# A change to a kernel

A Trainium2 kernel in raw Bass. Each change is traced through the code before it is run; then its result is given, and at the end why.

## The inputs

From the reference program:

~~~python
D_MODEL = 1024
BATCH = 1
SEQ = 256
DEPTH = 1
N_MEM = 256
MEM_HEADS = 4
MEM_HEAD_DIM = 128
MEM_WIDTH = MEM_HEADS * MEM_HEAD_DIM
GDN_HEADS = 4
GDN_HEAD_DIM = 128
GDN_WIDTH = GDN_HEADS * GDN_HEAD_DIM
GDN_CONV = 4
GDN_CHUNK = 64
CONV_WIDTH = 512
SHORT_CONV = 3
N_BRANCH = 3
N_EXPERTS = 32
TOP_K = 4
D_FF_EXPERT = 1024
SWIGLU_LIMIT = 7.0
SWIGLU_ALPHA = 1.702
MOE_BLOCK = 256
LN_EPS = 1e-5
RMS_EPS = 1e-6
DEEPNORM_ALPHA = (2 * DEPTH) ** 0.25
DEEPNORM_BETA = (8 * DEPTH) ** -0.25
IN_SPLIT_SIZES = (3 * GDN_WIDTH, GDN_HEADS, GDN_HEADS, GDN_WIDTH,
                  CONV_WIDTH, CONV_WIDTH, CONV_WIDTH, MEM_WIDTH, N_BRANCH * D_MODEL)
D_IN_PROJ = 3 * GDN_WIDTH + 2 * GDN_HEADS + GDN_WIDTH + 3 * CONV_WIDTH + MEM_WIDTH + N_BRANCH * D_MODEL
kernel_name = 'hybrid_gdn_shortconv_memxattn_moe_deepnorm'
_drawn_inputs = setup_inputs
def setup_inputs(seed: int = 0) -> dict:
    key = jax.random.key(seed)
    ks = jax.random.split(key, 24)
    f32 = jnp.float32
    L = DEPTH
    def nrm(k, shape, scale):
        return jax.random.normal(k, shape, f32) * scale
    dt = jnp.exp(jax.random.uniform(ks[7], (L, GDN_HEADS), f32, float(np.log(1e-3)), float(np.log(1e-1))))
    return {
        'x': nrm(ks[0], (BATCH, SEQ, D_MODEL), 1.0),
        'mem': nrm(ks[1], (BATCH, N_MEM, D_MODEL), 1.0),
        'ln0_g': 1.0 + nrm(ks[2], (D_MODEL,), 0.02),
        'ln0_b': nrm(ks[3], (D_MODEL,), 0.02),
        'w_in': nrm(ks[4], (L, D_MODEL, D_IN_PROJ), D_MODEL ** -0.5),
        'conv_qkv': nrm(ks[5], (L, GDN_CONV, 3 * GDN_WIDTH), GDN_CONV ** -0.5),
        'conv_mix': nrm(ks[6], (L, SHORT_CONV, CONV_WIDTH), SHORT_CONV ** -0.5),
        'a_log': jnp.log(jax.random.uniform(ks[8], (L, GDN_HEADS), f32, 1.0, 16.0)),
        'dt_bias': dt + jnp.log(-jnp.expm1(-dt)),
        'gdn_norm': 1.0 + nrm(ks[9], (L, GDN_HEAD_DIM), 0.02),
        'w_mem_kv': nrm(ks[10], (L, D_MODEL, 2 * MEM_WIDTH), D_MODEL ** -0.5),
        'w_br': nrm(ks[11], (L, N_BRANCH, GDN_WIDTH, D_MODEL), GDN_WIDTH ** -0.5),
        'w_o': nrm(ks[12], (L, D_MODEL, D_MODEL), DEEPNORM_BETA * D_MODEL ** -0.5),
        'ln1_g': 1.0 + nrm(ks[13], (L, D_MODEL), 0.02),
        'ln1_b': nrm(ks[14], (L, D_MODEL), 0.02),
        'w_router': nrm(ks[15], (L, D_MODEL, N_EXPERTS), D_MODEL ** -0.5),
        'b_router': nrm(ks[16], (L, N_EXPERTS), 0.01),
        'w_gate_up': nrm(ks[17], (L, N_EXPERTS, D_MODEL, 2 * D_FF_EXPERT), D_MODEL ** -0.5),
        'b_gate_up': nrm(ks[18], (L, N_EXPERTS, 2 * D_FF_EXPERT), 0.01),
        'w_down': nrm(ks[19], (L, N_EXPERTS, D_FF_EXPERT, D_MODEL), DEEPNORM_BETA * D_FF_EXPERT ** -0.5),
        'b_down': nrm(ks[20], (L, N_EXPERTS, D_MODEL), 0.01),
        'ln2_g': 1.0 + nrm(ks[21], (L, D_MODEL), 0.02),
        'ln2_b': nrm(ks[22], (L, D_MODEL), 0.02),
    }
def setup_inputs(seed=0):
    import zlib
    import numpy as np
    out = dict(_drawn_inputs(seed))
    spreads = {}
    factors = {'gdn_norm': 4.293,
     'b_router': 2.933,
     'b_gate_up': 8.0,
     'b_down': 8.0,
     'ln2_g': 2.751,
     'ln2_b': 2.828}
    for name, (base, spread) in spreads.items():
        noise = np.random.default_rng([zlib.crc32(name.encode()), seed]).standard_normal(out[name].shape)
        drawn = base * np.exp(spread * noise) if base else spread * noise
        out[name] = __import__('jax').numpy.asarray(drawn.astype(out[name].dtype))
    for name, factor in factors.items():
        out[name] = (out[name] * factor).astype(out[name].dtype)
    return out
~~~

## The kernel

This version passes the check below. Parts that the changes do not touch are left out, as marked.

~~~python
from contextlib import ExitStack
import concourse.bass as bass
from concourse import mybir
F32 = mybir.dt.float32
F32R = mybir.dt.float32r
I32 = mybir.dt.int32
U32 = mybir.dt.uint32
BF16 = mybir.dt.bfloat16
ALU = mybir.AluOpType
ACT = mybir.ActivationFunctionType
AX = mybir.AxisListType
P = 128
D = 1024
T = 256
NT = T // P
KD = D // P
H = 4
DH = 128
W = H * DH
NMEM = 256
CHUNK = 64
NPB = NT * H
LEVELS = 6
NE = 32
TOPK = 4
FF = 1024
CAP = 64
EXTRA = T * TOPK // CAP
ITEMS = NE + EXTRA + 1
SLOT = 4096
RAW = 3
PIECE = SLOT // 4
SPLITS = 3
EC = 6
RING = 10
ROUND = 5
ROUNDS = (NE - 2) // ROUND
TABLES = NE - 5
assert ROUND * EC % RING == 0 and ROUNDS * ROUND == NE - 2
LN_EPS = 1e-5
RMS_EPS = 1e-6
ALPHA = 2 ** 0.25
LIMIT = 7.0
SWIGLU_ALPHA = 1.702
NOT_HERE = 1000.0
BIG = 1e30
C_QKV, C_AB = 0, 3 * W
C_Z = C_AB + 2 * H
C_XC, C_GB, C_GC, C_QM = C_Z + W, C_Z + 2 * W, C_Z + 3 * W, C_Z + 4 * W
C_GL = C_Z + 5 * W
MIXER_SLOTS = (
# ... lines 52 to 55 left out
    + [("wo", 0), ("wo", W)]
)
N_MIX = len(MIXER_SLOTS)
GDN_STEPS = (
    ["scalars", "decay", "norms", "lengths", "scores", "tokens"]
    + ["lx0"] + [f"{half}{n}" for n in range(1, LEVELS) for half in ("lx", "xlx")]
    + ["kcum"]
    + [f"{half}{n}" for n in range(T // CHUNK) for half in ("vnew", "state")]
    + ["olen", "onorm"]
)
def mixer_schedule():
    order = [("memT", n) for n in range(3)] + [("prep", 0), ("memT", 3), ("prep", 1), ("prep", 2), ("ln", 0, 0)]
    order += [("km", 0), ("ln", 0, 1), ("km", 1), ("km", 2), ("km", 3)]
    order += [("hT", t, j) for t in range(NT) for j in range(2)] + [("ab", 0), ("abT", 0), ("log decay",)]
    order += [("vm", n) for n in range(NT)]
    order += [("g", "scalars"), ("qkv", 0), ("qkv", 1), ("g", "decay"), ("qkv", 2)]
    order += [("qkv", n) for n in range(3, 12)]
    g = [s for s in GDN_STEPS if s not in ("scalars", "decay", "olen", "onorm")]
    long = [(kind, n) for kind in ("z", "xc", "gc", "gb", "qm") for n in range(4)]
    order += [long.pop(0) for _ in range(2)]
    for unit in long:
        order += [unit]
        if unit not in (("xc", 0), ("xc", 2)):
            order += [("g", g.pop(0))]
        if unit[0] == "qm":
            order += [("score", unit[1])] + ([("soft", unit[1] - 1)] if unit[1] else [])
    order += [("soft", H - 1)]
    attention = [("pT", 0), ("pT", 1), ("ym", 0), ("pT", 2), ("ym", 1), ("pT", 3), ("ym", 2), ("ym", 3)]
    for n in range(KD):
        order += [("gate", 2, n)]
        order += [attention.pop(0)]
        order += [("g", s) for s in g[:2 if len(g) > KD - n else 1]]
        g = g[2 if len(g) > KD - n else 1:]
    assert not g and not attention
    for b in (2, 1, 0):
        order += [("gate", b, n) for n in range(KD)] if b < 2 else []
        for n in range(KD):
            order += [("br", b, n)]
            if b == 0:
                order += [("sum hi", n)] + ([("sum", n - 1)] if n else [])
            if b == 2:
                order += {0: [("g", "olen")], 3: [("g", "onorm")]}.get(n, [])
        order += [("sum", KD - 1)] if b == 0 else []
        order += [("ya", 0)] if b == 2 else []
    for n in range(2):
        order += [("wo", n, t) for t in range(NT)]
    order += [("ln", 1, t) for t in range(NT)]
    order += [("x1T", t, j) for t in range(NT) for j in range(2)] + [("logits", t) for t in range(NT)]
    order += [("rank", 0)]
    assert SPLITS == 3
    out, q = [], 0
    uses = {}
    for s in order:
        n = {"km": 1, "qkv": 1, "z": 1, "xc": 1, "gc": 1, "gb": 1, "qm": 1, "gate": 1}.get(s[0], 0)
        if s[0] == "br":
            n = s[2] % 2
            uses[s] = [q]
        if s[0] in ("vm", "wo"):
            n = 4 * (s[-1] == 0)
        if n:
            uses[s] = list(range(q, q + n))
            out += [("prep", m + SPLITS) for m in uses[s] if m + SPLITS < 4 * N_MIX]
            q += n
        out.append(s)
    assert q == 4 * N_MIX
    return out, uses
SCHEDULE, PIECES_OF = mixer_schedule()
NOT_UNITS = ("g", "prep", "ln", "ya", "sum hi", "sum", "soft", "log decay")
UNITS = [s for s in SCHEDULE if s[0] not in NOT_UNITS]
BANKS = 3
def hybrid_layer(nc, x, mem, ln0_g, ln0_b, w_in, conv_qkv, conv_mix, a_log, dt_bias, gdn_norm,
                 w_mem_kv, w_br, w_o, ln1_g, ln1_b, w_router, b_router, w_gate_up, b_gate_up,
                 w_down, b_down, ln2_g, ln2_b, out):
    with ExitStack() as ctx:
        def sb(name, shape, dt=F32, scope=ctx):
            return scope.enter_context(nc.sbuf_tensor(name, shape, dt))
        def sem(name):
            return ctx.enter_context(nc.semaphore(name))
        ROW_MIX = 4 * 3 * H
        ROW_NORM = ROW_MIX + 3 * H
        ROW_G = ROW_NORM + 1
        ROW_B, N_ROWS = ROW_G + KD, ROW_G + 2 * KD
        ps = [ctx.enter_context(nc.psum_tensor(f"bank{n}", [P, 512], F32)) for n in range(8)]
        class Space:
            def __init__(self, tensor, size):
                self.tensor, self.size, self.used = tensor, size, 0
            def at(self, start, *shape):
                n = 1
                for k in shape:
                    n *= k
                assert start + n <= self.size, (start + n, self.size)
                a = self.tensor[:, start:start + n]
                if len(shape) == 2:
                    a = a.rearrange("p (a b) -> p a b", b=shape[1])
                return a
            def new(self, *shape):
                a, n = self.at(self.used, *shape), 1
                for k in shape:
                    n *= k
                self.used += n
                return a
# ... lines 157 to 159 left out
        br_bc = sb("br_bc", [P, NE])
        ident = sb("ident", [P, P])
        ones = sb("ones", [P, P])
        block_upper = sb("block_upper", [P, P])
# ... lines 164 to 166 left out
        before = sb("before", [P, P])
        level_mask = sb("level_mask", [P, LEVELS, P], BF16)
        small_rows = sb("small_rows", [N_ROWS, P])
        small_cols = sb("small_cols", [P, N_ROWS])
        w_ab_hi = sb("w_ab_hi", [P, KD, 2 * H], F32R)
        w_ab_lo = sb("w_ab_lo", [P, KD, 2 * H], F32R)
# ... lines 173 to 188 left out
        early = ExitStack()
        EARLY = 22000
        e = Space(sb("early", [P, EARLY], scope=early), EARLY)
        R = 1024
        o_pad = e.used; qkv_pad = e.new(12, T + 3)
        squares = e.at(o_pad, 2 * H, T)
        T1, LTs = e.at(o_pad, NPB, P), [e.at(o_pad + R, NPB, P), e.at(o_pad + 2 * R, NPB, P)]
        nkcT, o_tok = e.at(o_pad, H, T), e.at(o_pad + R, NT, W)
        o_qkv = e.used; qkvT = e.new(12, T)
        blocks = e.at(o_qkv, LEVELS + 1, P)
        qT, kT, vT = qkvT[:, 0:H, :], qkvT[:, H:2 * H, :], qkvT[:, 2 * H:3 * H, :]
        kbe, vbeta = e.at(o_qkv + R, NPB, P), e.at(o_qkv + 2 * R, NPB, P)
        o_eb = e.used; expg = e.new(NPB, P)
        state, vnew = e.at(o_eb, H, DH), e.at(o_eb + W, H, DH)
        LT = e.new(NPB, P)
        kend = e.new(NPB, P)
# ... lines 205 to 207 left out
        decayT_o = e.used; decayT = e.new(NPB, P)
        yaT = e.at(decayT_o, H, T)
        o_gb = e.used; gb, xc = e.new(H, T), e.new(H, T)
        first_gates = e.at(o_gb, KD, T)
        upad_o = e.used; upad = e.new(H, T + 2)
        pT = e.at(upad_o, H, T)
        DEAD = e.used
        o_x = e.used; X, XT = e.new(NPB, P), e.new(NPB, P)
        lnp0 = e.at(o_x, 2, D)
        merged = e.at(o_x, KD, T)
        o_mem = e.used; mem_tok = e.new(NT, D)
        probs = e.at(o_mem, H, 2 * T).rearrange("p h (t m) -> p h t m", t=NT)
        gates = e.at(o_mem, KD, T)
        GATED = e.used
        act_hi, act_lo = (sb(n, [P, KD, T], F32R, early) for n in ("act_hi", "act_lo"))
        src_hi, src_lo = (sb(n, [P, KD, T], F32R, early) for n in ("src_hi", "src_lo"))
        w_ab, ab_rows = e.at(o_qkv + R, KD, 2 * H), e.at(o_qkv, T)
        w_hi, w_lo = (sb(n, [P, SPLITS, PIECE], F32R, early) for n in ("w_hi", "w_lo"))
        early.close()
        LATE = 36670
        l = Space(sb("late", [P, LATE]), LATE)
        first_slots = [l.new(SLOT) for _ in range(3)]
        bgu, bdown = l.new(512), l.new(512)
        gb_cols = l.new(2, KD)
        scratch = l.new(2, D)
        assert l.used <= DEAD
        x_slotT = l.new(4, P)
        x_tok = l.new(512)
        up1, gate1 = l.new(512), l.new(512)
# ... lines 237 to 254 left out
        late_slots = [l.new(SLOT) for _ in range(4)]
        x1T = l.at(l.used - KD * T, KD, T)
        X_COLS = [slice(2 * P * (b // 2) + b % 2, 2 * P * (b // 2 + 1), 2) for b in range(4)]
        RING_SLOTS = [raw[:, n, :] for n in range(RAW)] + first_slots + late_slots
# ... lines 259 to 263 left out
        x_in, mem_in = sem("x_in"), sem("mem_in")
        rows_in, ab_in, adt_in = sem("rows_in"), sem("ab_in"), sem("adt_in")
        lnp_in = [sem(f"lnp{n}_in") for n in range(3)]
        router_in, ebias_in = sem("router_in"), sem("ebias_in")
        piece_in = [sem(f"piece_in{n}") for n in range(4)]
# ... lines 269 to 279 left out
        cols_turned, cols_ready = sem("cols_turned"), sem("cols_ready")
        pool_chain, dve_chain, act_chain = sem("pool_chain"), sem("dve_chain"), sem("act_chain")
        ln_var, ln_root, ln_done = sem("ln_var"), sem("ln_root"), sem("ln_done")
        conv_done, silu_done = sem("conv_done"), sem("silu_done")
# ... lines 284 to 304 left out
        def bank_of(u):
            return unit_at[u] % BANKS
        def turn_of(u):
            return unit_at[u] // BANKS + 1
# ... lines 309 to 317 left out
        LO_ENGINE = ["dve" if q < 2 else "pool" if q % 2 == 0 or MIXER_SLOTS[q // 4][0] == "br" else "dve" for q in range(4 * N_MIX)]
        def lo_engine(q):
            return LO_ENGINE[q]
        def lo_count(q, who=None):
            return LO_ENGINE[:q + 1].count(who or LO_ENGINE[q])
        def piece_views(q):
            n, j = q // 4, q % 4
            kind = MIXER_SLOTS[n][0]
            flat, hi, lo = raw[:, n % RAW, :], w_hi[:, q % SPLITS, :], w_lo[:, q % SPLITS, :]
            if kind == "br":
                k, src = H, flat.rearrange("p (k n) -> p k n", k=H)[:, :, 2 * P * j:2 * P * (j + 1)]
            elif MIXER_SLOTS[n] == ("kv", W) or kind == "wo":
                k, src = 2, flat.rearrange("p (k n) -> p k n", k=KD)[:, 2 * j:2 * j + 2, :]
            else:
                k, src = KD, flat.rearrange("p (k n) -> p k n", k=KD)[:, :, P * j:P * (j + 1)]
            return src, hi.rearrange("p (k n) -> p k n", k=k), lo.rearrange("p (k n) -> p k n", k=k)
        def as_f32(a):
            return a.bitcast(F32)
        GP, GD, GA = {}, {}, {}
# ... lines 337 to 345 left out
        def act_gdn(act, name):
            a = nc.scalar
            if name == "decay":
                act.wait_ge(g_dve, GD["decay"])
                for n in range(2):
                    a.activation(expg[:, H * n:H * n + H, :].rearrange("p a b -> p (a b)"), ps[4 + n][:, :], ACT.Exp)
# ... lines 352 to 358 left out
            elif name == "tokens":
                act.wait_ge(g_pe, GP["tokens"])
                act.wait_ge(g_act, GA["decay"])
                for p in range(NPB):
                    ins = a.activation(kend[:, p, :], ps[4 + p // 4][:, (p % 4) * P:(p % 4 + 1) * P], ACT.Copy,
# ... lines 364 to 383 left out
        def nkcT_of(t):
            return nkcT[:, :, t * P:(t + 1) * P]
        def pt4(h):
            return pT[:, 2 * (h % 2):2 * (h % 2) + 2, :]
        def pe_gdn(pe, name):
            mm, tr = nc.tensor.matmul, nc.tensor.transpose
            def out4(n):
                return ps[4 + n // 4][:, (n % 4) * P:(n % 4 + 1) * P]
            def spread(a, t, n):
                return a[:, t, n:n + 1].broadcast_to([P, P])
            def chunk_T(a, p):
                return a[:, p % H, (p // H) * P:(p // H + 1) * P]
# ... lines 396 to 406 left out
            elif name == "norms":
                pe.wait_ge(g_dve_sq, 1)
                pe.wait_ge(g_dve, GD["decay"])
                pe.wait_ge(g_act, GA["decay"])
                for t in range(NT):
                    for n in range(2 * H):
# ... lines 413 to 488 left out
        def dve_gdn(v, name, step):
            d = nc.vector
            def flat(a):
                return a.rearrange("p a b -> p (a b)")
# ... lines 493 to 507 left out
            elif name == "norms":
                v.wait_ge(g_act, GA["decay"])
                step(d.tensor_tensor(bexp, bexp, beta, ALU.mult))
                step(d.tensor_copy(chunk_decay, expg[:, :, CHUNK - 1::CHUNK]))
# ... lines 512 to 539 left out
                def scaled(out, n, t, by):
                    by = by[:, t, :].rearrange("p (h a) -> p h a", a=1).broadcast_to([P, H, P])
                    return d.tensor_tensor(out[:, t * H:(t + 1) * H, :], ps[n][:, :].rearrange("p (h n) -> p h n", h=H), by, ALU.mult)
# ... lines 543 to 602 left out
        def wait_copied(eng, kind, count):
            units = [u for u in UNITS if u[0] == kind][:count]
            for b in range(BANKS):
                turns = [turn_of(u) for u in units if bank_of(u) == b]
                if turns:
                    eng.wait_ge(bank_free[b], max(turns))
        def prep_lo(eng, ops, q, who):
            if lo_engine(q) == who:
                src, hi, lo = piece_views(q)
                eng.wait_ge(split_hi, q + 1)
                ops.tensor_tensor(lo, src, as_f32(hi), ALU.subtract).then_inc(split_lo[who], 1)
        def slot_dma(sp, n):
            kind, c = MIXER_SLOTS[n]
# ... lines 616 to 629 left out
        def raw_spent(sp, n):
            for who in split_lo:
                sp.wait_ge(split_lo[who], lo_count(4 * n + 3, who))
        def chunk_dma(sp, c, gu, dn, dst, landed):
            if c < 4:
                src = gu[2 * P * c:2 * P * (c + 1), :].rearrange("(p k) n -> p (k n)", k=2)
            else:
                src = dn[4 * P * (c - 4):4 * P * (c - 3), :].rearrange("(p k) n -> p (k n)", k=4)
            sp.dma_start(dst, src).then_inc(landed, 16)
        RING_IN = raw_in + first_in + late_in
        MIXER_FILLS = [len(range(r or RAW, N_MIX, RAW)) if r < RAW else 0 for r in range(RING)]
        def ring_place(m, rounds=0):
            r = m % RING
            fill = m // RING + 1 + MIXER_FILLS[r]
            return RING_SLOTS[r], RING_IN[r], (rounds * (ROUND * EC // RING) + fill) * 16
        def item_places(i, rounds=0):
            return [ring_place(EC * i + c, rounds) for c in range(EC)]
        def further_places(i):
            return [(slot, landed, 16 * i + (count - 16 * (NE - 1))) for slot, landed, count in item_places(NE - 1)]
        def chunk_spent(eng, m, items=0):
            i, c = items + m // EC, m % EC
            if c == 3:
                eng.wait_ge(gu_done, i + 1)
            elif c == 5:
                eng.wait_ge(down_done, i + 1)
            else:
                eng.wait_ge(chunks_used, 4 * i + (c + 1 if c < 3 else 4))
        EARLY_CHUNKS = {15: 3, 16: 4, 17: 5}
        block = ctx.enter_context(nc.Block())
        @block.sync
        def _(sp):
            def bcast(dst, src, done):
                sp.dma_start(dst, src).then_inc(done, 16)
# ... lines 663 to 667 left out
            rows = small_rows
            sp.dma_start(rows[0:ROW_MIX, :], conv_qkv[0].rearrange("j (c p) -> (j c) p", p=P)).then_inc(rows_in, 16)
            sp.dma_start(rows[ROW_MIX:ROW_NORM, :], conv_mix[0].rearrange("j (c p) -> (j c) p", p=P)).then_inc(rows_in, 16)
            sp.dma_start(rows[ROW_NORM:ROW_G, :], gdn_norm).then_inc(rows_in, 16)
            sp.dma_start(rows[ROW_G:ROW_B, :], ln1_g[0].rearrange("(c p) -> c p", p=P)).then_inc(rows_in, 16)
            sp.dma_start(rows[ROW_B:N_ROWS, :], ln1_b[0].rearrange("(c p) -> c p", p=P)).then_inc(rows_in, 16)
            sp.dma_start(w_ab, w_in[0].rearrange("(k p) n -> p k n", p=P)[:, :, C_AB:C_AB + 2 * H]).then_inc(ab_in, 16)
            sp.dma_start(adt[:, 0, :], a_log.broadcast_to([P, H])).then_inc(adt_in, 16)
            sp.dma_start(adt[:, 1, :], dt_bias.broadcast_to([P, H])).then_inc(adt_in, 16)
# ... lines 677 to 690 left out
            for n, m in enumerate((ln1_g, ln1_b)):
                for c in range(2):
                    for q in range(2):
                        o = 512 * c + 256 * q
                        sp.dma_start(gb_cols[:, n, 4 * c + 2 * q:4 * c + 2 * q + 2],
                                     m[0, o:o + 2 * P].rearrange("(p k) -> p k", k=2)).then_inc(lnp_in[1], 16)
            for c in range(RAW):
                raw_spent(sp, N_MIX - RAW + (c - N_MIX) % RAW)
# ... lines 699 to 735 left out
        def _(pool):
            chain = [0]
            def step(ins):
                chain[0] += 1
                ins.then_inc(pool_chain, 1)
                pool.wait_ge(pool_chain, chain[0])
# ... lines 742 to 772 left out
            MASK_LEVEL = {("g", "tokens"): 0}
# ... lines 774 to 801 left out
        def _(act):
            chain = [0]
            a = nc.scalar
            def step(ins):
                chain[0] += 1
                ins.then_inc(act_chain, 1)
                act.wait_ge(act_chain, chain[0])
            def ln_root_of(n, t):
                act.wait_ge(ln_var, NT * n + t + 1)
                a.activation(ln_std[:, t:t + 1], ln_mv[:, t, 1:2], ACT.Sqrt, bias=eps_ln[:, 0:1]).then_inc(ln_root, 1)
            def bank(u, n=T):
                return ps[bank_of(u)][:, 0:n]
            def silu(n):
                act.wait_ge(conv_done, n + 1)
                a.activation(qkvT[:, n, :], qkvT[:, n, :], ACT.Silu).then_inc(silu_done, 1)
            act.wait_ge(consts, 2)
            a.copy(ln_std[:, 0:1], eps_ln)
            for s in SCHEDULE:
# ... lines 820 to 823 left out
                if kind == "prep":
# ... lines 825 to 833 left out
                    src, hi, _ = piece_views(q)
                    a.copy(hi, src).then_inc(split_hi, 1)
                elif kind == "memT":
                    a.copy(src_hi[:, 2 * s[1]:2 * s[1] + 2, :], bank(s, 512).rearrange("p (a b) -> p a b", a=2)).then_inc(bank_hi, 1)
# ... lines 838 to 919 left out
            def copy_rows(i):
                act.wait_ge(gathered, i + 1)
                a.copy(x_tok, ps[0][:, :]).then_inc(rows_copied, 1)
            def item(i):
                copy_rows(i + 1)
                act.wait_ge(gate_cut, i + 1)
                a.activation(sig1, gate1, ACT.Sigmoid, scale=SWIGLU_ALPHA).then_inc(sig_done, 1)
                act.wait_ge(hid_turned, i + 1)
                a.copy(hidT.rearrange("p a b -> p (a b)"), ps[3][:, :]).then_inc(hid_copied, 1)
                act.wait_ge(down_done, i + 1)
                a.copy(y_tok[0:64, :], ps[3][0:64, :]).then_inc(y_copied, 1)
# ... lines 931 to 941 left out
        def _(pe):
            mm = nc.tensor.matmul
            tr = nc.tensor.transpose
            def piece(q):
                pe.wait_ge(split_lo[lo_engine(q)], lo_count(q))
                _, hi, lo = piece_views(q)
                return hi, lo
            def three(o, l_hi, l_lo, r_hi, r_lo, start, stop):
                mm(o, l_hi, r_hi, start=start, stop=False)
                mm(o, l_hi, r_lo, start=False, stop=False)
                return mm(o, l_lo, r_hi, start=False, stop=stop)
            def project(s, rhs_hi, rhs_lo, c=0, nk=KD):
                hi, lo = piece(PIECES_OF[s][-1])
                for k in range(nk):
                    ins = three(ps[bank_of(s)][:, 0:T], hi[:, k, c * P:(c + 1) * P], lo[:, k, c * P:(c + 1) * P],
                                rhs_hi[:, k, :], rhs_lo[:, k, :], k == 0, k == nk - 1)
                ins.then_inc(bank_full[bank_of(s)], 1)
            def project_rows(s, lhs_hi, lhs_lo, sums=False):
                both = [s, s[:-1] + (1,)]
                for j, q in enumerate(PIECES_OF[s]):
                    hi, lo = piece(q)
                    if sums:
                        pe.wait_ge(sum_split, 2 * j + 2)
                    for t, u in enumerate(both):
                        if j == 0 and unit_at[u] >= BANKS:
                            pe.wait_ge(bank_free[bank_of(u)], turn_of(u) - 1)
                        for kk in range(2):
                            k = 2 * j + kk
                            ins = three(ps[bank_of(u)][:, :], lhs_hi[:, k, t * P:(t + 1) * P], lhs_lo[:, k, t * P:(t + 1) * P],
                                        hi[:, kk, :], lo[:, kk, :], k == 0, k == KD - 1)
                            if k == KD - 1:
                                ins.then_inc(bank_full[bank_of(u)], 1)
                    if j < 3:
                        ins.then_inc(joint_piece, 1)
            def residual(t):
                for k in range(KD):
                    ins = mm(ps[4 + 2 * t + k // 4][:, (k % 4) * P:(k % 4 + 1) * P], x1T[:, k, t * P:(t + 1) * P],
                             alpha_ident[:], start=(k % 4 == 0), stop=True, skip_group_check=True)
                ins.then_inc(x1_added, 1)
            def keep_warm(n):
                for _ in range(n):
                    mm(ps[7][:, 0:P], ident[:], ident[:], start=True, stop=True)
            pe.wait_ge(consts, 1)
            for s in SCHEDULE:
                kind = s[0]
                if kind == "g":
                    pe_gdn(pe, s[1])
                if kind in NOT_UNITS:
                    continue
                b = bank_of(s)
                bk = ps[b]
                if kind not in ("vm", "wo") and unit_at[s] >= BANKS:
                    pe.wait_ge(bank_free[b], turn_of(s) - 1)
                if kind == "memT":
                    if s[1] == 0:
                        pe.wait_ge(mem_in, 16)
                    for k in range(2):
                        for t in range(NT):
                            ins = tr(bk[:, k * T + t * P:k * T + (t + 1) * P],
                                     mem_tok[:, t, (2 * s[1] + k) * P:(2 * s[1] + k + 1) * P], ident[:])
                    ins.then_inc(bank_full[b], 1)
                elif kind == "km":
                    if s[1] == 0:
                        wait_copied(pe, "memT", 4)
                    project(s, src_hi, src_lo)
                elif kind == "vm":
                    if s[1] == 0:
                        project_rows(s, src_hi, src_lo)
                elif kind in ("hT", "x1T"):
                    t, j = s[1:]
                    if s == ("x1T", 0, 0):
                        keep_warm(12)
                    pe.wait_ge(ln_done, t + 1 if kind == "hT" else NT + t + 1)
                    for k in range(4):
                        ins = tr(bk[:, k * P:(k + 1) * P], hx[:, t, (4 * j + k) * P:(4 * j + k + 1) * P], ident[:])
                    ins.then_inc(bank_full[b], 1)
                elif kind == "ab":
                    pe.wait_ge(rows_in, 80)
                    tr(ps[3][:, 0:N_ROWS], small_rows[:, :], ident[0:N_ROWS, 0:N_ROWS]).then_inc(cols_turned, 1)
                    wait_copied(pe, "hT", 4)
                    pe.wait_ge(ab_split, 2)
                    for k in range(KD):
                        ins = three(bk[0:2 * H, 0:T], w_ab_hi[:, k, :], w_ab_lo[:, k, :], act_hi[:, k, :], act_lo[:, k, :],
                                    k == 0, k == KD - 1)
                    ins.then_inc(bank_full[b], 1)
                elif kind == "abT":
                    pe.wait_ge(bank_free[bank_of(("ab", 0))], turn_of(("ab", 0)))
                    for t in range(NT):
                        ins = tr(bk[:, t * 2 * H:(t + 1) * 2 * H], ab_rows[0:2 * H, t * P:(t + 1) * P], ident[0:2 * H, 0:2 * H])
                    ins.then_inc(bank_full[b], 1)
                elif kind in ("qkv", "z", "xc", "gc", "gb", "qm", "gate"):
                    project(s, act_hi, act_lo)
                elif kind == "score":
                    wait_copied(pe, "qm", s[1] + 1)
                    for t in range(NT):
                        ins = mm(bk[:, t * T:(t + 1) * T], qm[:, s[1], t * P:(t + 1) * P], kmT[:, s[1], :],
                                 start=True, stop=True)
                    ins.then_inc(bank_full[b], 1)
                elif kind == "pT":
                    pe.wait_ge(att_p, s[1] + 1)
                    for m in range(2):
                        for t in range(NT):
                            ins = tr(bk[:, m * T + t * P:m * T + (t + 1) * P], probs[:, s[1], t, m * P:(m + 1) * P], ident[:])
                    ins.then_inc(bank_full[b], 1)
                elif kind == "ym":
# ... lines 1047 to 1080 left out
            def gather():
                for t in range(NT):
                    for c in range(2):
                        ins = mm(ps[0][64 * c:64 * c + 64, :], onehot[:, t, :], hx[:, t, 512 * c:512 * (c + 1)],
                                 start=(t == 0), stop=(t == NT - 1))
                ins.then_inc(gathered, 1)
            def turn_tokens(i):
                pe.wait_ge(rows_copied, i + 1)
                for b in range(4):
                    ins = tr(ps[0][:, b * P:(b + 1) * P], x_tok[:, X_COLS[b]], ident[:])
                ins.then_inc(x_turned, 1)
            def bias():
                for c in range(2):
                    for n in range(2):
                        rows = slice(NE * (2 * n + c), NE * (2 * n + c + 1))
                        mm(ps[1 + n][64 * c:64 * c + 64, :], e_row[rows, :], bgu[rows, :], start=True, stop=False)
# ... lines 1097 to 1124 left out
            def turn_ranks(i):
                pe.wait_ge(sc_copied, i)
                for t in range(NT):
                    tr(ps[3][0:NE, t * P:(t + 1) * P], ranks[:, t, 0:NE], ident[:])
                for t in range(NT):
                    ins = tr(ps[3][0:NE, T + t * P:T + (t + 1) * P], weights[:, t, 0:NE], ident[:])
                ins.then_inc(r_cols, 1)
            def first_of_further():
                pe.wait_ge(r_turned, 1)
                mm(ps[3][0:NE, 0:1], before[0:NE, 0:NE], ext[0:NE, :], start=True, stop=True)
                mm(ps[3][:, 1:2], ones[0:NE, :], ext[0:NE, :], start=True, stop=True)
                for t in range(NT):
                    for c in range(2):
                        r = 2 * t + c
                        ins = mm(ps[3][NE * r:NE * (r + 1), P:2 * P], weights[:, t, 0:NE], ident[:], start=True, stop=True)
                ins.then_inc(r_cols, 1)
# ... lines 1141 to 1156 left out
            def turn_hidden(i):
                pe.wait_ge(hid_done, i + 1)
                for c in range(4):
                    ins = tr(ps[3][:, c * P:(c + 1) * P], h_tok[:, c:4 * P:4], ident[:])
                ins.then_inc(hid_turned, 1)
            def down(i, places):
                pe.wait_ge(hid_copied, i + 1)
                for q in range(2):
                    slot, landed, count = places[4 + q]
                    pe.wait_ge(landed, count)
                    w = slot.rearrange("p (k n) -> p k n", k=4)
                    for kk in range(4):
                        for c in range(2):
                            ins = mm(ps[3][64 * c:64 * c + 64, :], hidT[:, kk, 64 * q:64 * q + 64],
                                     w[:, kk, c * 512:(c + 1) * 512], start=(q == 0 and kk == 0),
                                     stop=(q == 1 and kk == 3))
                    ins.then_inc(chunks_used if q < 1 else down_done, 1)
            def turn_scatter(i):
                pe.wait_ge(y_copied, 2 * i + 2)
                for t in range(NT):
                    ins = tr(ps[3][:, t * P:(t + 1) * P], onehot_w[:, t, :], ident[:])
                ins.then_inc(sc_turned, 1)
            def scatter_tile(t, done=None):
                for c in range(2):
                    ins = mm(ps[4 + 2 * t + c][:, :], scatter[64 * c:64 * c + 64, t * P:(t + 1) * P],
                             y_tok[64 * c:64 * c + 64, :], start=False, stop=True, skip_group_check=True)
                    if done is not None:
                        ins.then_inc(done, 1)
            def scatter_add(i):
                pe.wait_ge(sc_copied, i + 1)
                for t in range(NT):
                    scatter_tile(t)
# ... lines 1189 to 1198 left out
            def item(i, places, tables=False):
                gate_up(i, places, tables=tables)
                scatter_add(i - 1)
                turn_hidden(i)
                turn_tokens(i + 1)
                down(i, places)
# ... lines 1205 to 1215 left out
            for t in range(NT):
                ins = tr(ps[0][:, t * P:(t + 1) * P], onehot_w[:, t, :], ident[:])
            ins.then_inc(sc_turned, 1)
            pe.wait_ge(sc_copied, n_items)
# ... lines 1220 to 1223 left out
        def _(v):
            d = nc.vector
            chain = [0]
            def step(ins):
                chain[0] += 1
                ins.then_inc(dve_chain, 1)
                v.wait_ge(dve_chain, chain[0])
            def half_stats(t, c):
                return d.bn_stats(ln_stats[t][c], hx[:, t, 512 * c:512 * c + 512])
            def variance(t):
                d.bn_aggr(ln_mv[:, t, :], tiny.at(12 * t, 12)).then_inc(ln_var, 1)
            def normalise(n, t, params=None):
                xt = hx[:, t, :]
                v.wait_ge(ln_root, NT * n + t + 1)
                step(d.reciprocal(ln_rstd[:, t:t + 1], ln_std[:, t:t + 1]))
                v.wait_ge(ln_var, NT * n + t + 1)
                if params is None:
                    ins = d.tensor_scalar(xt, xt, ln_mv[:, t, 0:1], ln_rstd[:, t:t + 1], ALU.subtract, ALU.mult)
                else:
                    step(d.scalar_tensor_tensor(out=xt, in0=xt, scalar=ln_mv[:, t, 0:1], in1=params[:, 0, :],
                                                op0=ALU.subtract, op1=ALU.mult))
                    ins = d.scalar_tensor_tensor(out=xt, in0=xt, scalar=ln_rstd[:, t:t + 1], in1=params[:, 1, :],
                                                 op0=ALU.mult, op1=ALU.add)
                ins.then_inc(ln_done, 1)
                v.wait_ge(ln_done, NT * n + t + 1)
            hi_parts = 0
            for s in SCHEDULE:
                kind = s[0]
                if kind == "g":
                    dve_gdn(v, s[1], step)
                    continue
                if kind == "prep":
                    prep_lo(v, d, s[1], "dve")
                    continue
                if kind == "ln":
                    n, t = s[1:]
                    if n == 0:
                        if t == 0:
                            v.wait_ge(x_in, 16)
                            v.wait_ge(lnp_in[0], 32)
                        step(half_stats(t, 0))
                        step(half_stats(t, 1))
                        variance(t)
                        normalise(0, t, lnp0)
                        if t == 1:
                            v.wait_ge(ab_in, 16)
                            step(d.tensor_copy(w_ab_hi[:], w_ab))
                            d.tensor_tensor(w_ab_lo[:], w_ab, as_f32(w_ab_hi[:]), ALU.subtract).then_inc(ab_split, 2)
                    elif t == 1:
                        normalise(1, t)
                    continue
                if kind == "ya":
                    v.wait_ge(ya_hi, 1)
                    d.tensor_tensor(src_lo[:, 0:H, :], yaT, as_f32(src_hi[:, 0:H, :]), ALU.subtract).then_inc(ya_split, 1)
                    continue
                if kind == "log decay":
                    v.wait_ge(ab_act, 2)
                    step(d.tensor_tensor(t_c, t_c, t_b, ALU.add))
# ... lines 1282 to 1284 left out
                    ins.then_inc(g_dve_scal, 1)
                    continue
                if kind == "soft":
                    h = s[1]
                    v.wait_ge(bank_free[bank_of(("score", h))], turn_of(("score", h)))
                    step(d.reciprocal(s_rec[:, h, :], s_sum[:, h, :]))
                    for t in range(NT):
                        ins = d.tensor_scalar(probs[:, h, t, :], probs[:, h, t, :], s_rec[:, h, t:t + 1], None, ALU.mult)
                    ins.then_inc(att_p, 1)
                    continue
                if kind == "sum":
                    c = s[1]
                    v.wait_ge(sum_hi, c + 1)
                    d.tensor_tensor(act_lo[:, c, :], merged[:, c, :], as_f32(act_hi[:, c, :]), ALU.subtract).then_inc(sum_split, 1)
                    continue
                if kind == "sum hi":
                    continue
                bk = ps[bank_of(s)]
                free = bank_free[bank_of(s)]
                def full():
                    v.wait_ge(bank_full[bank_of(s)], turn_of(s))
                if kind in ("memT", "hT", "ym"):
                    hi_parts += 1
                    v.wait_ge(bank_hi, hi_parts)
                    if kind == "memT":
                        hi, lo = (p[:, 2 * s[1]:2 * s[1] + 2, :] for p in (src_hi, src_lo))
                        src = bk[:, :].rearrange("p (a b) -> p a b", a=2)
                    elif kind == "hT":
                        t, j = s[1:]
                        hi, lo = (p[:, 4 * j:4 * j + 4, t * P:(t + 1) * P] for p in (act_hi, act_lo))
                        src = bk[:, :].rearrange("p (a b) -> p a b", b=P)
                    else:
                        hi, lo = (p[:, s[1], :] for p in (src_hi, src_lo))
                        src = bk[:, 0:T]
                    d.tensor_tensor(lo, src, as_f32(hi), ALU.subtract).then_inc(free, 1)
                elif kind == "qkv":
                    c = s[1]
                    v.wait_ge(bank_free[bank_of(s)], turn_of(s))
                    o = qkvT[:, c, :]
                    step(d.tensor_scalar(o, qkv_pad[:, c, 0:T], small_cols[:, c:c + 1], None, ALU.mult))
                    for j in range(1, 4):
                        ins = d.scalar_tensor_tensor(out=o, in0=qkv_pad[:, c, j:j + T], scalar=small_cols[:, 12 * j + c:12 * j + c + 1],
                                                     in1=o, op0=ALU.mult, op1=ALU.add)
                        if j < 3:
                            step(ins)
                    ins.then_inc(conv_done, 1)
                    if c == 11:
                        v.wait_ge(silu_done, 12)
                        d.tensor_tensor(squares, qkvT[:, 0:2 * H, :], qkvT[:, 0:2 * H, :], ALU.mult).then_inc(g_dve_sq, 1)
                elif kind == "ab":
                    v.wait_ge(cols_turned, 1)
                    d.tensor_copy(small_cols[:], ps[3][:, 0:N_ROWS]).then_inc(cols_ready, 1)
                    v.wait_ge(cols_ready, 1)
                    full()
                    d.tensor_copy(ab_rows[0:2 * H, :], bk[0:2 * H, 0:T]).then_inc(free, 1)
                elif kind == "abT":
                    full()
                    v.wait_ge(adt_in, 32)
                    ab = bk[:, 0:NT * 2 * H].rearrange("p (t n) -> p t n", t=NT)
                    for t in range(NT):
                        step(d.tensor_tensor(pre_g[:, t, :], ab[:, t, 0:H], adt[:, 1, :], ALU.add))
                    d.tensor_copy(beta, ab[:, :, H:2 * H]).then_inc(free, 1)
                    v.wait_ge(free, turn_of(s))
                    step(d.tensor_scalar(t_a, pre_g, -1.0, None, ALU.mult))
                    d.tensor_tensor(t_b, t_a, pre_g, ALU.min).then_inc(ab_dve, 1)
# ... lines 1350 to 1356 left out
                elif kind == "gb":
# ... lines 1358 to 1360 left out
                    o = xc[:, c, :]
                    step(d.tensor_scalar(o, upad[:, c, 0:T], small_cols[:, ROW_MIX + c:ROW_MIX + c + 1], None, ALU.mult))
                    for j in range(1, 3):
                        step(d.scalar_tensor_tensor(out=o, in0=upad[:, c, j:j + T], scalar=small_cols[:, ROW_MIX + 4 * j + c:ROW_MIX + 4 * j + c + 1],
                                                    in1=o, op0=ALU.mult, op1=ALU.add))
                    v.wait_ge(bank_free[bank_of(s)], turn_of(s))
# ... lines 1367 to 1443 left out
            def expert_row(i):
                return d.tensor_scalar(e_row, part_iota[:, 0:CAP], ids[:, bass.ds(i, 1)], None,
                                       ALU.is_equal)
            def one_hots(i):
                for t in range(NT):
                    ins = d.tensor_scalar(onehot[:, t, :], slot_iota[:, 0:CAP], ranks[:, t, bass.ds(i, 1)], None, ALU.is_equal)
                ins.then_inc(onehots, 1)
            def weighted_one_hots(i):
                for t in range(NT):
                    d.tensor_scalar(onehot_w[:, t, :], slot_iota, ranks[:, t, bass.ds(i, 1)],
                                    weights[:, t, bass.ds(i, 1)], ALU.is_equal, ALU.mult)
            def over_slots(n):
                a = gb_cols[:, n, :].rearrange("p (c b a) -> p b c a", c=2, a=1)
                return a.broadcast_to([P, 4, 2, CAP])
            def copy_tokens(i):
                v.wait_ge(x_turned, i + 1)
                slots = x_slotT.rearrange("p b (c n) -> p b c n", c=2)
                d.tensor_tensor(slots, ps[0][:, :].rearrange("p (b c n) -> p b c n", b=4, c=2), over_slots(0),
                                ALU.mult).then_inc(tokens_cut, 1)
                v.wait_ge(tokens_cut, i + 1)
                d.tensor_tensor(slots, slots, over_slots(1), ALU.add).then_inc(tokens_in, 1)
            def hidden(i):
                v.wait_ge(gate_done, i + 1)
                d.tensor_scalar(gate1, ps[1][:, :], LIMIT, None, ALU.min).then_inc(gate_cut, 1)
                v.wait_ge(sig_done, i + 1)
                d.tensor_tensor(gate1, gate1, sig1, ALU.mult).then_inc(gate_sig, 1)
                v.wait_ge(gu_done, i + 1)
                d.tensor_scalar(up1, ps[2][:, :], LIMIT, -LIMIT, ALU.min, ALU.max).then_inc(up_cut, 1)
                v.wait_ge(gate_sig, i + 1)
                v.wait_ge(up_cut, i + 1)
                d.scalar_tensor_tensor(out=h_tok, in0=up1, scalar=1.0, in1=gate1, op0=ALU.add, op1=ALU.mult).then_inc(hid_done, 1)
            def copy_y(i):
                v.wait_ge(down_done, i + 1)
                d.tensor_copy(y_tok[64:128, :], ps[3][64:128, :]).then_inc(y_copied, 1)
            def copy_scatter(i):
                v.wait_ge(sc_turned, i + 1)
                d.tensor_copy(scatter, ps[3][:, 0:T]).then_inc(sc_copied, 1)
# ... lines 1481 to 1486 left out
            weighted_one_hots(0)
            v.wait_ge(lnp_in[1], 128)
            copy_tokens(0)
            one_hots(1)
# ... lines 1491 to 1494 left out
            def item(i, tables=None):
                one_hots(i + 1)
                copy_scatter(i - 1)
                weighted_one_hots(i)
                if tables is not None:
                    tables()
                hidden(i)
                expert_row(i + 1)
                copy_tokens(i + 1)
                copy_y(i)
# ... lines 1505 to 1530 left out
            d.tensor_copy(scatter, ps[0][:, 0:T]).then_inc(sc_copied, 1)
            v.wait_ge(lnp_in[2], 32)
            for t in range(NT):
                for c in range(2):
                    v.wait_ge(half_done, 2 * t + c + 1)
                    ins = d.bn_stats(ln_stats[t][c], ps[4 + 2 * t + c][:, :])
                step(ins)
                d.bn_aggr(ln_mv[:, t, :], tiny.at(12 * t, 12)).then_inc(ln_var, 1)
            for t in range(NT):
                v.wait_ge(ln_var, NT * 2 + t + 1)
# ... lines 1541 to 1548 left out
_INS = ['x', 'mem', 'ln0_g', 'ln0_b', 'w_in', 'conv_qkv', 'conv_mix', 'a_log', 'dt_bias', 'gdn_norm',
        'w_mem_kv', 'w_br', 'w_o', 'ln1_g', 'ln1_b', 'w_router', 'b_router', 'w_gate_up', 'b_gate_up',
        'w_down', 'b_down', 'ln2_g', 'ln2_b']
_OUTS = [((1, T, D), 'float32')]
def kernel(**inputs):
# ... lines 1554 to 1559 left out
    for name in _INS:
        a = _np.ascontiguousarray(inputs[name])
        arrays[f"in_{name}_dram"] = a
        args.append(nc.dram_tensor(f"in_{name}_dram", a.shape, _mybir.dt.from_np(a.dtype), kind="ExternalInput").ap())
    for i, (shape, dtype) in enumerate(_OUTS):
        dt = _mybir.dt.from_np(_np.dtype(dtype))
        args.append(nc.dram_tensor(f"out_{i}_dram", shape, dt, kind="ExternalOutput").ap())
# ... lines 1567 to 1570 left out
~~~

## The check

Each version is built for the chip and then run in the instruction-level simulator with its race detector on. The run must end, and the outputs must be finite and agree with the reference within bounds. A version can fail by a data race, a semaphore race, a deadlock, NaN or inf, wrong values, a read of memory that it has not written, or a refusal by the build. The simulator fills memory that was never written with NaN and refuses most reads of bytes that still belong to an earlier tile.

## Change 1, to the kernel above

~~~diff
--- before.py
+++ after.py
@@ -65,11 +65,12 @@
 )
 def mixer_schedule():
     order = [("memT", n) for n in range(3)] + [("prep", 0), ("memT", 3), ("prep", 1), ("prep", 2), ("ln", 0, 0)]
-    order += [("km", 0), ("ln", 0, 1), ("km", 1), ("km", 2), ("km", 3)]
-    order += [("hT", t, j) for t in range(NT) for j in range(2)] + [("ab", 0), ("abT", 0), ("log decay",)]
+    order += [("km", 0), ("ln", 0, 1), ("km", 1), ("km", 2), ("cols",), ("km", 3)]
     order += [("vm", n) for n in range(NT)]
-    order += [("g", "scalars"), ("qkv", 0), ("qkv", 1), ("g", "decay"), ("qkv", 2)]
-    order += [("qkv", n) for n in range(3, 12)]
+    order += [("hT", t, j) for t in range(NT) for j in range(2)]
+    order += [("qkv", 0), ("qkv", 1), ("ab", 0), ("qkv", 2), ("abT", 0), ("log decay",), ("qkv", 3)]
+    order += [("g", "scalars"), ("qkv", 4), ("qkv", 5), ("g", "decay")]
+    order += [("qkv", n) for n in range(6, 12)]
     g = [s for s in GDN_STEPS if s not in ("scalars", "decay", "olen", "onorm")]
     long = [(kind, n) for kind in ("z", "xc", "gc", "gb", "qm") for n in range(4)]
     order += [long.pop(0) for _ in range(2)]
@@ -120,7 +121,7 @@
     assert q == 4 * N_MIX
     return out, uses
 SCHEDULE, PIECES_OF = mixer_schedule()
-NOT_UNITS = ("g", "prep", "ln", "ya", "sum hi", "sum", "soft", "log decay")
+NOT_UNITS = ("g", "prep", "ln", "ya", "sum hi", "sum", "soft", "log decay", "cols")
 UNITS = [s for s in SCHEDULE if s[0] not in NOT_UNITS]
 BANKS = 3
 def hybrid_layer(nc, x, mem, ln0_g, ln0_b, w_in, conv_qkv, conv_mix, a_log, dt_bias, gdn_norm,
@@ -986,6 +987,9 @@
                 kind = s[0]
                 if kind == "g":
                     pe_gdn(pe, s[1])
+                if kind == "cols":
+                    pe.wait_ge(rows_in, 80)
+                    tr(ps[3][:, 0:N_ROWS], small_rows[:, :], ident[0:N_ROWS, 0:N_ROWS]).then_inc(cols_turned, 1)
                 if kind in NOT_UNITS:
                     continue
                 b = bank_of(s)
@@ -1016,8 +1020,6 @@
                         ins = tr(bk[:, k * P:(k + 1) * P], hx[:, t, (4 * j + k) * P:(4 * j + k + 1) * P], ident[:])
                     ins.then_inc(bank_full[b], 1)
                 elif kind == "ab":
-                    pe.wait_ge(rows_in, 80)
-                    tr(ps[3][:, 0:N_ROWS], small_rows[:, :], ident[0:N_ROWS, 0:N_ROWS]).then_inc(cols_turned, 1)
                     wait_copied(pe, "hT", 4)
                     pe.wait_ge(ab_split, 2)
                     for k in range(KD):
@@ -1030,6 +1032,8 @@
                         ins = tr(bk[:, t * 2 * H:(t + 1) * 2 * H], ab_rows[0:2 * H, t * P:(t + 1) * P], ident[0:2 * H, 0:2 * H])
                     ins.then_inc(bank_full[b], 1)
                 elif kind in ("qkv", "z", "xc", "gc", "gb", "qm", "gate"):
+                    if s == ("qkv", 0):
+                        wait_copied(pe, "hT", 4)
                     project(s, act_hi, act_lo)
                 elif kind == "score":
                     wait_copied(pe, "qm", s[1] + 1)
@@ -1260,10 +1264,10 @@
                     if n == 0:
                         if t == 0:
                             v.wait_ge(x_in, 16)
-                            v.wait_ge(lnp_in[0], 32)
                         step(half_stats(t, 0))
                         step(half_stats(t, 1))
                         variance(t)
+                        v.wait_ge(lnp_in[0], 32)
                         normalise(0, t, lnp0)
                         if t == 1:
                             v.wait_ge(ab_in, 16)
@@ -1296,6 +1300,11 @@
                     c = s[1]
                     v.wait_ge(sum_hi, c + 1)
                     d.tensor_tensor(act_lo[:, c, :], merged[:, c, :], as_f32(act_hi[:, c, :]), ALU.subtract).then_inc(sum_split, 1)
+                    continue
+                if kind == "cols":
+                    v.wait_ge(cols_turned, 1)
+                    d.tensor_copy(small_cols[:], ps[3][:, 0:N_ROWS]).then_inc(cols_ready, 1)
+                    v.wait_ge(cols_ready, 1)
                     continue
                 if kind == "sum hi":
                     continue
@@ -1332,9 +1341,6 @@
                         v.wait_ge(silu_done, 12)
                         d.tensor_tensor(squares, qkvT[:, 0:2 * H, :], qkvT[:, 0:2 * H, :], ALU.mult).then_inc(g_dve_sq, 1)
                 elif kind == "ab":
-                    v.wait_ge(cols_turned, 1)
-                    d.tensor_copy(small_cols[:], ps[3][:, 0:N_ROWS]).then_inc(cols_ready, 1)
-                    v.wait_ge(cols_ready, 1)
                     full()
                     d.tensor_copy(ab_rows[0:2 * H, :], bk[0:2 * H, 0:T]).then_inc(free, 1)
                 elif kind == "abT":
~~~

### Trace

1. Hunks in diff order.
 - `mixer_schedule`: a `("cols",)` entry goes in before `("km", 3)`. `vm` moves ahead of `hT`. `ab`, `abT` and `log decay` move in among `qkv` 0 to 3. `g scalars` and `g decay` move to sit around `qkv` 4 and 5.
 - `NOT_UNITS`: gains `"cols"`.
 - PE: the transpose of `small_rows` into `ps[3]` moves from `ab` to `cols`. `qkv` 0 gains `wait_copied(pe, "hT", 4)`.
 - DVE `ln`: the `lnp_in[0]` wait moves from before the statistics to before `normalise`.
 - DVE: the copy of `ps[3]` into `small_cols` moves from `ab` to `cols`.

2. Unit numbers and banks under the new order.
 - `memT` is 0 to 3, `km` 4 to 7, `vm` 8 and 9, `hT` 10 to 13.
 - `qkv` 0 is 14, `qkv` 1 is 15, `ab` is 16, `qkv` 2 is 17, `abT` is 18, `qkv` 3 is 19.
 - With `BANKS = 3`, `qkv` 0 sits in bank 2, turn 5. `qkv` 1 is in bank 0, turn 6; `ab` in bank 1, turn 6; `abT` in bank 0, turn 7.
 - `cols` has no unit number, so `continue` on `NOT_UNITS` must come before `bank_of`. On PE it does. On DVE the new branch ends in `continue` before `bk = ps[bank_of(s)]`. The ACT dispatch (820 to 823) and the Pool loop are left out.

3. Is `cols` itself sound? PE waits `rows_in` at 80, which is five DMAs of 16, all on `small_rows`. `N_ROWS` is 48 + 12 + 1 + 16 = 77, so the transpose writes 77 columns of `ps[3]`, outside unit banks 0 to 2. DVE waits `cols_turned` 1, copies, and waits `cols_ready` 1. The first printed reader of `small_cols` on DVE is the `qkv` 0 convolution, later in the same stream. That closes it.

4. Can the moved `vm` stall? `project_rows` waits `bank_free` for units 8 and 9, whose banks were last held by units 5 and 6 (`km` 1 and 2). Both precede it in the schedule. Its `src_hi` and `src_lo` were completed by `wait_copied(pe, "memT", 4)` at `km` 0. The weight pieces keep their order, because `ab` and `abT` use none: `km` takes 0 to 3, `vm` 4 to 7, `qkv` starts at 8. The extra printed waits form no cycle.

5. Does `qkv` 0 read whole activations? The new `wait_copied(pe, "hT", 4)` covers units 10 to 13. It waits for the DVE subtraction that writes `act_lo` and increments `bank_free`; DVE itself waited for `bank_hi`, so `act_hi` is complete too. Closed. `hi_parts` still counts `memT`, then `hT`, then `ym`, so its numbers hold.

6. Is the `lnp0` wait late enough? The statistics read only `hx`. `lnp0` is first read inside `normalise(0, t, lnp0)`, after `v.wait_ge(lnp_in[0], 32)`. Closed.

7. Which early buffers do `ab` and `qkv` share? The line is `w_ab, ab_rows = e.at(o_qkv + R, KD, 2 * H), e.at(o_qkv, T)`, with `o_qkv = e.used; qkvT = e.new(12, T)`.
 - `w_ab` is 64 columns at `o_qkv + 1024`, which is the start of `qkvT[:, 4, :]`. Its last printed reads are the `w_ab_hi` and `w_ab_lo` instructions at `("ln", 0, 1)`. `ab_split` orders PE's use of the copies, and chunk 4 is written at `qkv` 4, much later on the same DVE. PE's `ab` waited for `ab_split`, DVE later waited for `ab`'s full bank, so the reads are done.
 - `ab_rows` is 256 columns at `o_qkv`, which is exactly `qkvT[:, 0, :]`.

8. Who touches `qkvT[:, 0, :]`, and when? Before the change `ab` and `abT` both preceded `qkv` 0, so `ab_rows` was dead by the time the convolution wrote there. Now DVE runs:
 - `qkv` 0: `o = qkvT[:, c, :]`, four steps over columns 0 to 255 of all 128 partitions, then `conv_done` 1;
 - `qkv` 1: waits `bank_free[0]` at 6, convolves chunk 1, `conv_done` 2;
 - `ab`: `full()` waits `bank_full[1]` at 6, then `d.tensor_copy(ab_rows[0:2 * H, :], bk[0:2 * H, 0:T])`.
 The last instruction overwrites partitions 0 to 7 of q chunk 0, all 256 tokens, which `squares` and `qT` read later. Nothing rewrites the convolution afterwards.

9. Is that overwrite ordered with ACT? `silu(0)` waits only `conv_done` 1, then reads and writes `qkvT[:, 0, :]` and increments `silu_done`. The only printed DVE wait on `silu_done` is at `c == 11`, far after `ab`. What DVE knows of ACT at `ab` is the release of `qkv` 1's bank, if ACT makes that release. PE's `ab` waits only for `hT`, `ab_split` and unit 13's release, none of which covers `silu(0)`. The ACT branch that places the `silu` calls is left out. If `silu(0)` comes after the `qkv` 1 release, it and the DVE copy share bytes with no order between them. If before, that release can carry order, and the damage is only in values.

10. A second conflict: `abT` has PE read `ab_rows[0:2 * H, ...]` after `ab`'s `bank_free`. No printed wait there mentions `silu_done`, so a late `silu(0)` would also rewrite what PE transposes into `beta` and `pre_g`. `abT`'s bank wait is on unit 15, `qkv` 1, already known at step 9.

11. Weighing. The clobber of `qkvT[0:8, 0, :]` is certain on every schedule, so the version cannot give the right q for head 0. The kind of the first report depends on where ACT issues `silu(0)`. A convolution has to finish between `qkv` 0's release and `silu(0)`, so a lag behind the next copy is the likely placement. In that case the race detector meets an ACT access and a DVE write of the same bytes, unordered, before any output is compared. Wrong values are the second possibility. The forecast is a data race on `ab_rows` against `qkvT[:, 0, :]`.

Verdict before the run: it fails with a data race (chance of passing: 3 in 100).

### Result

The version failed with a data race.

~~~text
RaceCondition: Single-core race (core 0)
WRITE(early) without proper synchronization with prior op WRITE(early) which is Activation instruction #33, but this WRITE is only synchronized with Activation instructions through #32.
Prior Instruction I-787 : ACT Activation wait:S[conv_done]>=1 out=[dt.float32@early_set+3108:[[22000, 128], [1, 256]]] in=[dt.float32@early_set+3108:[[22000, 128], [1, 256]], 0, 1, 0] func=ActivationFunctionType.Silu  update:S[silu_done]++1
Current Instruction I-5265 : DVE TensorCopy wait:S[bank_full1]>=6 out=[dt.float32@early_set+3108:[[22000, 8], [1, 256]]] in=[dt.float32@bank1_set:[[512, 8], [1, 256]]]  update:S[bank_free1]++1
~~~

## Trying a fix

Steps 8 and 9 found this. The current instruction, I-5265, is the `ab_rows` copy (8 partitions, offset 3108 = 12 * 259); the prior one, I-787, is `silu(0)`, Activation #33, with the wait covering only #32. `ab_rows` needs bytes no convolution has yet filled.

~~~diff
--- before.py
+++ after.py
@@ -223,5 +223,5 @@
         act_hi, act_lo = (sb(n, [P, KD, T], F32R, early) for n in ("act_hi", "act_lo"))
         src_hi, src_lo = (sb(n, [P, KD, T], F32R, early) for n in ("src_hi", "src_lo"))
-        w_ab, ab_rows = e.at(o_qkv + R, KD, 2 * H), e.at(o_qkv, T)
+        w_ab, ab_rows = e.at(o_qkv + R, KD, 2 * H), e.at(o_qkv + 11 * T, T)
         w_hi, w_lo = (sb(n, [P, SPLITS, PIECE], F32R, early) for n in ("w_hi", "w_lo"))
         early.close()
~~~

`ab_rows` moves to `qkvT[:, 11, :]`, clear of `w_ab` and `blocks`. DVE waits for the full bank of `abT`, so PE's read is over before DVE convolves chunk 11, and `silu(11)` waits for that. No semaphore count or space total changes. The risks are an overlay in the left-out lines and a second fault in the moved `vm`, `abT` or decay work; a pass is likely. Chance of passing: 77 in 100.

The patched version passed the check.

The pass confirms that `ab_rows` fits in `qkvT[:, 11, :]`; it was not run on a chip. The patch cures the fault: chunk 0 keeps its convolution, and no wait is added. It gives up nothing of the change and takes no new space. Any of chunks 5 to 10 would serve by the same printed order, since each is convolved after `abT`. The forecast named the left-out overlays as a risk; the run showed no conflict there.

## Why change 1 failed

The rule comes from the code's aliases and waits: two views of the same columns need the last use of a value in one to end before the other writes over it, across engines. Before the change `ab` and `abT` preceded `qkv` 0, and DVE's `full()` in `abT` waited for PE's transpose. After it, DVE copies `ab_rows` into chunk 0 when the convolution there is done and its readers are still to come, and nothing orders that copy with `silu(0)`. A wait for `silu_done` alone would order the two writes and still leave the wrong q. A chip would be harmed: the Trainium skill's architecture page calls unsynced concurrent access a real hazard.

The trace in hindsight. The forecast was right. Step 8 decided it by setting `ab_rows` against `qkvT[:, 0, :]`, and step 9 named the pair; both hold.

Step 9 left open whether `qkv` 1's bank release covers `silu(0)`, since the ACT branch is left out, and step 11 ranked a race first. The message shows that it does not. The second conflict, in step 10, is gone from the patched version too: `silu(0)` touches chunk 0 only, and PE now reads `ab_rows` in chunk 11, which is convolved only after DVE has waited for that read.

To carry over. When a schedule is reordered, list every view made with `at(...)` on the moved unit's buffers and check that the last use of a value in one alias still comes before the other writes over it, with a wait across engines.
